# A change to a kernel

A Trainium2 kernel in raw Bass. Each change is traced through the code before it is run; then its result is given, and at the end why.

## The inputs

From the reference program:

~~~python
D_MODEL = 1024
BATCH = 1
SEQ = 512
DEPTH = 1
DEC_BATCH = 1
DEC_SEQ = 32
PAST_LEN = 256
CHUNK = 64
N_META = 16
D_CONV = D_MODEL
CONV_K = 31
N_HEADS = 16
HEAD_DIM = D_MODEL // N_HEADS
D_ATTN = N_HEADS * HEAD_DIM
D_FF = 4 * D_MODEL
Q_BLOCK = 128
EPS = 1e-6
ATTN_SCALE = HEAD_DIM ** -0.5
OFF_Q = 2 * D_CONV
OFF_K = OFF_Q + D_ATTN
OFF_V = OFF_K + D_ATTN
OFF_G = OFF_V + D_ATTN
D_IN = OFF_G + 2 * D_MODEL
kernel_name = "stickbreak_conformer_hybrid_step"
_drawn_inputs = setup_inputs
def setup_inputs(seed: int = 0) -> dict:
    key = jax.random.key(seed)
    ks = jax.random.split(key, 20)
    nrm = jax.random.normal
    f32 = jnp.float32
    return {
        "x_prompt": nrm(ks[0], (BATCH, SEQ, D_MODEL), f32),
        "x_sample": nrm(ks[1], (DEC_BATCH, DEC_SEQ, D_MODEL), f32),
        "cache_k": nrm(ks[2], (DEPTH, DEC_BATCH, PAST_LEN, N_HEADS, HEAD_DIM), f32),
        "cache_v": nrm(ks[3], (DEPTH, DEC_BATCH, PAST_LEN, N_HEADS, HEAD_DIM), f32),
        "cache_conv": 0.5 * nrm(ks[4], (DEPTH, DEC_BATCH, CONV_K - 1, D_CONV), f32),
        "meta": nrm(ks[5], (N_META, D_MODEL), f32),
        "g_mix": 1.0 + 0.1 * nrm(ks[6], (DEPTH, D_MODEL), f32),
        "w_in": nrm(ks[7], (DEPTH, D_MODEL, D_IN), f32) * D_MODEL ** -0.5,
        "w_dw": nrm(ks[8], (DEPTH, CONV_K, D_CONV), f32) * CONV_K ** -0.5,
        "b_dw": 0.02 * nrm(ks[9], (DEPTH, D_CONV), f32),
        "g_ln_conv": 1.0 + 0.1 * nrm(ks[10], (DEPTH, D_CONV), f32),
        "b_ln_conv": 0.02 * nrm(ks[11], (DEPTH, D_CONV), f32),
        "w_pw2": nrm(ks[12], (DEPTH, D_CONV, D_MODEL), f32) * D_CONV ** -0.5,
        "w_out": nrm(ks[13], (DEPTH, D_MODEL, D_MODEL), f32) * D_MODEL ** -0.5,
        "g_mlp": 1.0 + 0.1 * nrm(ks[14], (DEPTH, D_MODEL), f32),
        "w_up": nrm(ks[15], (DEPTH, D_MODEL, D_FF), f32) * D_MODEL ** -0.5,
        "w_down": nrm(ks[16], (DEPTH, D_FF, D_MODEL), f32) * D_FF ** -0.5,
        "g_final": 1.0 + 0.1 * nrm(ks[17], (D_MODEL,), f32),
    }
def setup_inputs(seed=0):
    import zlib
    import numpy as np
    out = dict(_drawn_inputs(seed))
    spreads = {}
    factors = {'b_dw': 4.637, 'b_ln_conv': 8.0}
    for name, (base, spread) in spreads.items():
        noise = np.random.default_rng([zlib.crc32(name.encode()), seed]).standard_normal(out[name].shape)
        drawn = base * np.exp(spread * noise) if base else spread * noise
        out[name] = __import__('jax').numpy.asarray(drawn.astype(out[name].dtype))
    for name, factor in factors.items():
        out[name] = (out[name] * factor).astype(out[name].dtype)
    return out
~~~

## The kernel

This version passes the check below. Parts that the changes do not touch are left out, as marked.

~~~python
from contextlib import ExitStack
import concourse.bass as bass
from concourse import mybir
P = 128
ACT = mybir.ActivationFunctionType
ALU = mybir.AluOpType
F32 = mybir.dt.float32
F32R = mybir.dt.float32r
BF16 = mybir.dt.bfloat16
D = 1024
KC = D // P
HEADS, HD = 16, 64
META, SEQ, DEC = 16, 512, 32
PAST = 256
TAPS = 31
PAD = TAPS - 1
FF = 4 * D
EPS = 1e-6
TOK = META + SEQ + DEC
OUTTOK = SEQ + DEC
HALF, HALFO = TOK // 2, OUTTOK // 2
KEYS = 5 * P
NEG = -1e30
LOOP_UNITS = 6
N_LOOP = KC * LOOP_UNITS
RING_LOOP, RING = 3, 4
# ... lines 27 to 37 stand in the diff
S_CACHE0, S_CACHE1, S_OWN = (2, 272), (2, 448), (1, 416)
BANKS = (0, 2, 1)
BANK_COLS = (512, 448, 480)
S_PV = 448
def build(nc, x_prompt, x_sample, cache_k, cache_v, cache_conv, meta, g_mix, w_in, w_dw, b_dw,
# ... lines 43 to 48 left out
    win_v = weight(w_in[0], "in")
# ... lines 50 to 57 left out
    nkp, nvp, nks, nvs = rows(new_k_prompt), rows(new_v_prompt), rows(new_k_sample), rows(new_v_sample)
    ncp = new_conv_prompt[0, 0].rearrange("t (n c) -> t n c", c=P)
    ncs = new_conv_sample[0, 0].rearrange("t (n c) -> t n c", c=P)
    with ExitStack() as ctx:
        def sb(name, shape, dt=F32, where=ctx):
            return where.enter_context(nc.sbuf_tensor(name, shape, dt))
        def sem(name):
            return ctx.enter_context(nc.semaphore(name))
        w_raw = sb("w_raw", [P, RING, KC, P])
# ... lines 67 to 71 left out
        ident = sb("ident", [P, P])
# ... lines 73 to 79 left out
        neg_diag = sb("neg_diag", [P, P], BF16)
        neg_last = sb("neg_last", [P, N_LAST], BF16)
        cw = sb("cw", [P, KC, PAD + TAPS])
        vecs = sb("vecs", [P, 6 * KC])
# ... lines 84 to 89 stand in the diff
        SUMS = 704
        def ring_end(buf):
            return buf[:, RING_LOOP].rearrange("p k c -> p (k c)")[:, 0:SUMS]
        sums, sums_hi, sums_lo = ring_end(w_raw), ring_end(w_hi), ring_end(w_lo)
# ... lines 94 to 96 left out
        late = ExitStack()
        u_hi = sb("u_hi", [P, KC, OUTTOK], F32R, where=late)
        u_lo = sb("u_lo", [P, KC, OUTTOK], F32R, where=late)
        late.close()
# ... lines 101 to 104 left out
        loop = ExitStack()
        vT = sb("vT", [P, KEYS], where=loop)
        ck_tok = sb("ck_tok", [P, 2, P], where=loop)
# ... lines 108 to 114 left out
        qT = sb("qT", [P, OUTTOK], where=loop)
        ckT = sb("ckT", [P, 2 * P], where=loop)
        a_sb = sb("a_sb", [P, TOK], where=loop)
# ... lines 118 to 123 left out
        kT = sb("kT", [P, KEYS], where=loop)
        v_tok = sb("v_tok", [P, 5, P], where=loop)
        k_tok = sb("k_tok", [P, 5, P], where=loop)
        glu_tok = sb("glu_tok", [92, P], where=loop)
        cv_tok = sb("cv_tok", [P, 2, P], where=loop)
        CTX_CACHE = PAD + META + SEQ
        CTX_S = CTX_CACHE + PAD
        CONV_COLS = CTX_S + DEC - META - PAD
        conv_in = sb("conv_in", [P, CTX_S + DEC], where=loop)
        acc = sb("acc", [P, 2, CONV_COLS], where=loop)
# ... lines 134 to 139 stand in the diff
        part = sb("part", [P, 2, OUTTOK], where=post)
        sum_sq = sb("sum_sq", [P, OUTTOK], where=post)
        rows_back = ExitStack()
        y_tok = sb("y_tok", [P, 5, D], where=rows_back)
        rows_back.close()
        s_hi = sb("s_hi", [P, KC, OUTTOK], F32R, where=post)
        s_lo = sb("s_lo", [P, KC, OUTTOK], F32R, where=post)
        post.close()
        mid.close()
        dense = ctx.enter_context(nc.psum_tensor("dense", [P, 2, 2, 512], F32))
        z = ctx.enter_context(nc.psum_tensor("z", [P, 3, 512], F32))
        pv = ctx.enter_context(nc.psum_tensor("pv", [P, 512], F32))
        x_loaded = [sem(f"x_loaded{t}") for t in range(X_TILES)]
        rows_loaded = sem("rows_loaded")
        raw_loop = [sem(f"raw_loop{n}") for n in range(LOOP_UNITS)]
        raw_post = [sem(f"raw_post{n}") for n in range(4)]
        ck_loaded, cv_loaded = sem("ck_loaded"), sem("cv_loaded")
        hi_done, lo_done = sem("hi_done"), sem("lo_done")
        tile_done = sem("tile_done")
        emptied = [sem("emptied0"), sem("emptied1")]
        consts, mats = sem("consts"), sem("mats")
        rows_turned, rows_kept = sem("rows_turned"), sem("rows_kept")
        sq_done, root_done, diag_done, spread = (sem(n) for n in ("sq_done", "root_done", "diag_done", "spread"))
        sums_step, sums_done, sumshi_done = sem("sums_step"), sem("sums_done"), sem("sumshi_done")
        eps_set, mean_kept = sem("eps_set"), sem("mean_kept")
# ... lines 165 to 171 stand in the diff
        q_kept, ckT_kept, k_kept, v_kept = sem("q_kept"), sem("ckT_kept"), sem("k_kept"), sem("v_kept")
        vtok_kept, ktok_kept, glutok_kept = sem("vtok_kept"), sem("ktok_kept"), sem("glutok_kept")
        z_scored, abs_done, exp_done, log_done = sem("z_scored"), sem("abs_done"), sem("exp_done"), sem("log_done")
        sp_done, sphi_done, splo_done = sem("sp_done"), sem("sphi_done"), sem("splo_done")
        cum_done, prob_done, pv_done = sem("cum_done"), sem("prob_done"), sem("pv_done")
        mix_s_done, mix_done, gates_done = sem("mix_s_done"), sem("mix_done"), sem("gates_done")
        kv_out = sem("kv_out")
        sumy_done, mean_done, centred, ysq_done, ssum_done = (sem(n) for n in ("sumy_done", "mean_done", "centred", "ysq_done", "ssum_done"))
        var_done, u_done, silu_done, s_ready = (sem(n) for n in ("var_done", "u_done", "silu_done", "s_ready"))
        m_done, mhi_done, m_ready = (sem(n) for n in ("m_done", "mhi_done", "m_ready"))
        x2sq_done, x2sum_done, ss2_done = (sem(n) for n in ("x2sq_done", "x2sum_done", "ss2_done"))
        h2_ready, u32_done, uhi_done, u_ready = (sem(n) for n in ("h2_ready", "u32_done", "uhi_done", "u_ready"))
        fin_done = sem("fin_done")
        xg_done, turned, half_kept = sem("xg_done"), sem("turned"), sem("half_kept")
        y_by_dve, y_by_act, y_out = sem("y_by_dve"), sem("y_by_act"), sem("y_out")
        zeroed = sem("zeroed")
        POOL_LOWS = (3, 5, 7)
        def lows_before(k):
            by_pool = sum(c < k for c in POOL_LOWS)
# ... lines 191 to 197 stand in the diff
            return dense[:, slot, :, 0:half]
        def cols2(ap, half):
            return ap.rearrange("p (h c) -> p h c", c=half)
        block = ctx.enter_context(nc.Block())
        @block.sync
        def _(sync):
            for t, dst, src in ((0, x_tok[0:META, 0, :], meta), (0, x_tok[META:P, 0, :], xp[0:P - META]),
                                (1, x_tok[:, 1, :], xp[P - META:2 * P - META]), (2, x_tok[:, 2, :], xp[2 * P - META:3 * P - META]),
                                (3, x_tok[:, 3, :], xp[3 * P - META:4 * P - META]),
                                (4, x_tok[0:META, 4, :], xp[4 * P - META:SEQ]), (4, x_tok[META:META + DEC, 4, :], xs)):
                sync.dma_start(dst, src).then_inc(x_loaded[t], 16)
# ... lines 209 to 211 left out
            sync.dma_start(cw_rows[0:PAD, :], cache_conv[0, 0]).then_inc(rows_loaded, 16)
            sync.dma_start(cw_rows[PAD:, :], w_dw[0]).then_inc(rows_loaded, 16)
            BASE = [2 * KC, 3 * KC, 4 * KC, 0, KC, 6 * KC]
            def loads(i, first):
                for u in range(LOOP_UNITS):
                    if not (first and u < RING_LOOP):
                        sync.wait_ge(lo_done, LOOP_UNITS * i + u - 2)
                    sync.dma_start(w_raw[:, u % RING_LOOP], win_v[:, :, bass.ds(BASE[u] + i, 1), :].rearrange("p k n c -> p k (n c)")).then_inc(raw_loop[u], 16)
                    if u == 0:
                        if not first:
                            sync.wait_ge(ckT_kept, i)
                        sync.dma_start(ck_tok[:], ck_v[:, :, bass.ds(i, 1), :].rearrange("p t n c -> p t (n c)")).then_inc(ck_loaded, 16)
                    if u == 5:
                        if not first:
                            sync.wait_ge(pv_done, 2 * i)
                        sync.dma_start(cv_tok[:], cv_v[:, :, bass.ds(i, 1), :].rearrange("p t n c -> p t (n c)")).then_inc(cv_loaded, 16)
            loads(0, True)
            with sync.Fori(1, KC) as i:
                loads(i, False)
            for n in range(4):
# ... lines 232 to 238 stand in the diff
                    sync.dma_start(w_raw[:, n], view(n)).then_inc(raw_post[n], 16)
            load_group(1, lambda n: win_v[:, :, 5 * KC + 4 + n, :])
            for first_group, view in ((2, wpw_v), (4, wout_v)):
                with sync.Fori(0, 2) as j:
# ... lines 243 to 309 left out
        def _(pe):
            def claim(slot, n):
                pe.wait_ge(emptied[slot], n)
            def passes(wslot, slot, m_hi, m_lo, c0, half, k):
                for n, (w, m) in enumerate(((w_hi, m_hi), (w_hi, m_lo), (w_lo, m_hi))):
                    for h in range(2):
                        mm = nc.tensor.matmul(dense[:, slot, h, 0:half], w[:, wslot, k, :], m[:, k, c0 + h * half:c0 + (h + 1) * half],
                                              start=(k == 0 and n == 0), stop=(k == KC - 1 and n == 2))
                return mm
            def dense_unit(wslot, slot, m_hi, m_lo, c0, half, chunk_ready=None):
                for k in range(KC):
                    if chunk_ready is not None:
                        pe.wait_ge(chunk_ready[0], chunk_ready[1] + k)
                    mm = passes(wslot, slot, m_hi, m_lo, c0, half, k)
# ... lines 324 to 328 left out
            for t in range(X_TILES):
# ... lines 330 to 333 left out
                for k in range(KC):
                    mm = nc.tensor.transpose(dense[:, t % 2, k // 4, (k % 4) * P:(k % 4) * P + n], x_tok[0:n, t, k * P:(k + 1) * P], ident[0:n, 0:n])
                mm.then_inc(tile_done, 1)
            pe.wait_ge(rows_loaded, 16 * 8)
            for k in range(KC):
                nc.tensor.transpose(z[:, 0, k * 61:(k + 1) * 61], cw_rows[:, k * P:(k + 1) * P], ident[0:61, 0:61])
            nc.tensor.transpose(z[:, 1, 0:6 * KC], vec_rows[:], ident[0:6 * KC, 0:6 * KC]).then_inc(rows_turned, 1)
            for t in range(X_TILES):
                n = P if t < 4 else META + DEC
                pe.wait_ge(diag_done, t + 1)
                dst = z[:, 2, t * P:(t + 1) * P] if t < 4 else pv[:, 0:n]
                mm = nc.tensor.matmul(dst, ones[0:n, :], diag[0:n, t, 0:n], start=(t in (0, 4)), stop=True, skip_group_check=True)
            mm.then_inc(spread, 1)
            pe.wait_ge(mats, 6)
            def scores(i, hh, first=False):
# ... lines 349 to 373 stand in the diff
            def cumulate(head):
                pe.wait_ge(splo_done, 4 * head + 4)
                def add(m, dst, n, parts, src):
                    for part_ in parts:
                        mm = nc.tensor.matmul(z[:, dst[0], dst[1]:dst[1] + n], m[:], part_[src], start=False, stop=False, skip_group_check=True)
                    return mm
                def own(m, dst, n, src):
                    return add(m, dst, n, (sp_hi, sp_lo), (slice(None), src[0], slice(src[1], src[1] + n)))
                def summed(m, dst, n, src):
                    return add(m, dst, n, (sums_hi, sums_lo), (slice(None), src))
# ... lines 384 to 394 left out
            def values(i, hh, first=False):
                r = slice(hh * HD, (hh + 1) * HD)
                head = 2 * i + hh
                if hh == 0:
                    pe.wait_ge(vtok_kept, i + 1)
                    pe.wait_ge(cv_loaded, 16 * (i + 1))
                    if not first:
                        pe.wait_ge(mix_done, i)
                pe.wait_ge(prob_done, 3 * head + 3)
                for n, (bank, off, cols, q0) in enumerate(KT):
                    nc.tensor.matmul(pv[r, q0:SEQ], v_tok[:, n, r], prob[:, bank, off:off + cols], start=(n == 0), stop=False, skip_group_check=True)
                nc.tensor.matmul(pv[r, SEQ - META:SEQ], v_tok[:, 4, r], prob[:, LAST[0], LAST[1]:LAST[1] + META], start=False, stop=True, skip_group_check=True)
                for n, ((bank, off), v) in enumerate(((S_CACHE0, cv_tok[:, 0, r]), (S_CACHE1, cv_tok[:, 1, r]), (S_OWN, v_tok[:, 4, r]))):
                    mm = nc.tensor.matmul(z[r, 1, S_PV:S_PV + DEC], v, prob[:, bank, off:off + DEC], start=(n == 0), stop=(n == 2), skip_group_check=True)
                mm.then_inc(pv_done, 1)
            def turn_back(src, slot):
# ... lines 411 to 427 stand in the diff
                    pe.wait_ge(lo_done, LOOP_UNITS * i + u + 1)
                    dense_unit(u % RING_LOOP, slot, r_hi, r_lo, META if out_only else 0, HALFO if out_only else HALF)
                if first:
                    for u in range(2):
                        claim(u, X_EMPTIED[u])
                    for k in range(KC):
                        by_dve, by_pool = lows_before(k + 1)
                        if k in POOL_LOWS:
                            pe.wait_ge(r_ready_pool, by_pool)
# ... lines 437 to 440 left out
                        q_end = passes(0, 0, r_hi, r_lo, META, HALFO, k)
                        if k == KC - 1:
                            q_end.then_inc(tile_done, 1)
                        if k == 0:
# ... lines 445 to 475 stand in the diff
            def unit(g, n, m_hi, m_lo, ready=None):
                pe.wait_ge(lo_done, N_LOOP + 4 * g + n + 1)
                claim(n % 2, X_EMPTIED[n % 2] + 2 * g + n // 2)
                dense_unit(n, n % 2, m_hi, m_lo, 0, HALFO, ready)
            def group(g, m_hi, m_lo, ready=None):
                for n in range(4):
                    unit(g, n, m_hi, m_lo, ready)
            def gate_conv(f):
                pe.wait_ge(lo_done, N_LOOP + f + 1)
                if f >= 2:
                    claim(f % 2, X_EMPTIED[f % 2] + f // 2)
# ... lines 487 to 493 stand in the diff
            values(KC - 1, 1)
            gate_conv(2)
            gate_conv(3)
            pe.wait_ge(sumy_done, KC)
            for h in range(2):
                mm = nc.tensor.matmul(z[:, h, 0:HALFO], ones[:], sum_y[:, h * HALFO:(h + 1) * HALFO], start=True, stop=True)
            mm.then_inc(mean_done, 1)
# ... lines 501 to 503 left out
            for h in range(2):
                mm = nc.tensor.matmul(z[:, h, 0:HALFO], ones[:], sum_sq[:, h * HALFO:(h + 1) * HALFO], start=True, stop=True)
            mm.then_inc(var_done, 1)
# ... lines 507 to 515 left out
            for h in range(2):
                mm = nc.tensor.matmul(z[:, h, 0:HALFO], ones[:], n32[:, 1, h * HALFO:(h + 1) * HALFO], start=True, stop=True)
# ... lines 518 to 520 left out
            def tokens_back(f):
# ... lines 522 to 524 left out
                for t in range(4):
                    dst = pv if t == 3 else z[:, t]
                    mm = nc.tensor.transpose(dst[:, (f % 4) * P:(f % 4 + 1) * P], xT[:, f, META + t * P:META + (t + 1) * P], ident[:])
# ... lines 528 to 551 left out
            for t in range(5):
                n = P if t < 4 else DEC
                mm = nc.tensor.matmul(dense[0:n, 1, 0, t:t + 1], n32[:, 1, t * P:t * P + n], ones[:, 0:1], start=(t == 0), stop=True, skip_group_check=True)
            mm.then_inc(ss2_done, 1)
        @block.scalar
        def _(act):
            def high(s, raw_sem, raw_count, free_tile):
                act.wait_ge(raw_sem, raw_count)
                if free_tile is not None:
                    act.wait_ge(tile_done, free_tile)
                nc.scalar.activation(w_hi[:, s], w_raw[:, s], ACT.Copy).then_inc(hi_done, 1)
# ... lines 563 to 579 left out
            nc.scalar.activation(cw[:].rearrange("p k r -> p (k r)"), z[:, 0, 0:KC * 61], ACT.Copy).then_inc(rows_kept, 1)
            act.wait_ge(spread, 1)
            nc.scalar.activation(rstd[:, 0:4 * P], z[:, 2], ACT.Copy)
            nc.scalar.activation(rstd[:, 4 * P:], pv[:, 0:TOK - 4 * P], ACT.Copy).then_inc(rstd_done, 1)
            def inverse_root(psum_sem, count, step, cols, half):
                act.wait_ge(psum_sem, count)
                nc.scalar.activation(cols2(rstd[:, 0:cols], half), z[:, 0:2, 0:half], ACT.Ln, scale=1.0 / D, bias=eps_col[:, 0:1]).then_inc(ln_step, 1)
                act.wait_ge(ln_step, step)
                nc.scalar.activation(rstd[:, 0:cols], rstd[:, 0:cols], ACT.Exp, scale=-0.5).then_inc(rstd_done, 1)
            def split_high(n, cols, ready, ready_count, dst, done):
                act.wait_ge(ready, ready_count)
                nc.scalar.activation(dst, n32[:, n % 2, 0:cols], ACT.Copy).then_inc(done, 1)
# ... lines 592 to 597 stand in the diff
                act.wait_ge(s_abs, count)
# ... lines 599 to 605 stand in the diff
                    nc.scalar.activation(ez[:, b, 0:c], z[:, b, 0:c], ACT.Abs).then_inc(abs_done, 1)
                def e(n):
                    b, c = BANKS[n], BANK_COLS[BANKS[n]]
                    act.wait_ge(abs_done, 3 * head + n + 1)
                    nc.scalar.activation(ez[:, b, 0:c], ez[:, b, 0:c], ACT.Exp, scale=-1.0).then_inc(exp_done, 1)
                def l(n):
                    b, c = BANKS[n], BANK_COLS[BANKS[n]]
                    act.wait_ge(exp_done, 3 * head + n + 1)
                    nc.scalar.activation(ez[:, b, 0:c], ez[:, b, 0:c], ACT.Ln, bias=1.0).then_inc(log_done, 1)
                def h(n):
                    b, c = BANKS[n], BANK_COLS[BANKS[n]]
                    act.wait_ge(sp_done, 3 * head + n + 1)
                    nc.scalar.activation(sp_hi[:, b, 0:c], sp[:, b, 0:c], ACT.Copy).then_inc(sphi_done, 1)
                def hs(_):
# ... lines 620 to 625 stand in the diff
                for b in BANKS:
                    c = BANK_COLS[b]
                    nc.scalar.activation(prob[:, b, 0:c], z[:, b, 0:c], ACT.Exp).then_inc(prob_done, 1)
            def rows_out(buf, prompt, sample, i):
                n = bass.ds(i, 1)
# ... lines 631 to 650 stand in the diff
                act.dma_start(ncs[:, bass.ds(i, 1), :].rearrange("t n c -> t (n c)"), glu_tok[92 - PAD:92, :]).then_inc(kv_out, 16)
# ... lines 652 to 703 stand in the diff
                        high_post(g, n)
                    body(n)
            def gate_conv(f, func):
                act.wait_ge(tile_done, FIRST_POST + f + 1)
                nc.scalar.activation(cols2(gate_c[:, f, :], HALFO), psum2(f % 2, HALFO), func).then_inc(emptied[f % 2], 1)
# ... lines 709 to 714 left out
            def silu(ks):
                for k in ks:
                    act.wait_ge(u_done, k + 1)
# ... lines 718 to 727 stand in the diff
            gate_conv(0, ACT.Sigmoid)
            high_post(0, 2)
            gate_conv(1, ACT.Sigmoid)
            high_post(0, 3)
            gate_conv(2, ACT.Sigmoid)
            high_post(1, 0)
            gate_conv(3, ACT.Sigmoid)
            high_post(1, 1)
# ... lines 736 to 821 left out
        def _(dve):
# ... lines 823 to 850 left out
            def conv(i, taps):
                for k in taps:
                    src, w, dst = conv_in[:, META + k:META + k + CONV_COLS], cw_cur[:, PAD + k:PAD + k + 1], acc[:, k % 2, :]
                    if k < 2:
                        nc.vector.tensor_scalar(dst, src, w, None, ALU.mult).then_inc(tap_done, 1)
                    else:
                        dve.wait_ge(tap_done, TAPS * i + k - 1)
                        nc.vector.scalar_tensor_tensor(dst, src, w, dst, ALU.mult, ALU.add).then_inc(tap_done, 1)
            def gate_mix(i):
# ... lines 860 to 862 left out
                nc.vector.tensor_tensor(mixed_cur[:, SEQ:], z[:, 1, S_PV:S_PV + DEC], gate_a[:, SEQ:], ALU.mult).then_inc(mix_s_done, 1)
                nc.vector.tensor_tensor(mixed_cur[:, 0:SEQ], pv[:], gate_a[:, 0:SEQ], ALU.mult).then_inc(mix_done, 1)
            def attn_gate(i):
                dve.wait_ge(ga_ln, i + 1)
                nc.vector.scalar_tensor_tensor(cols2(gate_a[:], HALFO), psum2(1, HALFO), 0.0, cols2(gate_a[:], HALFO), ALU.min, ALU.subtract).then_inc(ga_log, 1)
            def conv_end(i):
                y_cur = yconv[:, bass.ds(i, 1), :].rearrange("p n c -> p (n c)")
                dve.wait_ge(tap_done, TAPS * (i + 1))
                nc.vector.scalar_tensor_tensor(y_cur[:, 0:SEQ], acc[:, 0, 0:SEQ], bdw_cur[:, 0:1], acc[:, 1, 0:SEQ], ALU.add, ALU.add)
# ... lines 872 to 878 stand in the diff
                    if not first:
                        conv(prev, CONV[n])
                def softplus_sum(head, n):
                    b, c = BANKS[n], BANK_COLS[BANKS[n]]
                    dve.wait_ge(log_done, 3 * head + n + 1)
                    nc.vector.scalar_tensor_tensor(sp[:, b, 0:c], z[:, b, 0:c], 0.0, ez[:, b, 0:c], ALU.max, ALU.add).then_inc(sp_done, 1)
                def softplus_low(head, n):
                    b, c = BANKS[n], BANK_COLS[BANKS[n]]
                    dve.wait_ge(sphi_done, 3 * head + n + 1)
                    nc.vector.tensor_tensor(sp_lo[:, b, 0:c], sp[:, b, 0:c], sp_hi[:, b, 0:c].bitcast(F32), ALU.subtract).then_inc(splo_done, 1)
                n1, n2, n3 = (KT[j][2] for j in (1, 2, 3))
                o3 = KT[3][1]
                def tile_sums(head):
                    dve.wait_ge(sp_done, 3 * head + 3)
                    nc.vector.tensor_copy(sums[:, S2.start:S2.start + n2 - n3], sp[:, 2, 0:n2 - n3])
                    nc.vector.tensor_tensor(sums[:, S2.stop - n3:S2.stop], sp[:, 2, n2 - n3:n2], sp[:, 2, o3:o3 + n3], ALU.add)
                    nc.vector.tensor_tensor(sums[:, CC], sp[:, 2, S_CACHE0[1]:S_CACHE0[1] + DEC], sp[:, 2, S_CACHE1[1]:S_CACHE1[1] + DEC], ALU.add)
                    nc.vector.tensor_copy(sums[:, 0:n1 - n2], sp[:, 1, 0:n1 - n2]).then_inc(sums_step, 1)
                    dve.wait_ge(sums_step, 2 * head + 1)
                    last = sums[:, S2.stop - META:S2.stop]
                    nc.vector.tensor_tensor(last, last, sp[:, 1, LAST[1]:LAST[1] + META], ALU.add).then_inc(sums_step, 1)
                    dve.wait_ge(sums_step, 2 * head + 2)
                    nc.vector.tensor_tensor(sums[:, n1 - n2:n1], sp[:, 1, n1 - n2:n1], sums[:, S2], ALU.add).then_inc(sums_done, 1)
                def sums_low(head):
                    dve.wait_ge(sumshi_done, head + 1)
                    nc.vector.tensor_tensor(sums_lo, sums, sums_hi.bitcast(F32), ALU.subtract).then_inc(splo_done, 1)
                def keep_keys(t, slot, dst, kept):
# ... lines 906 to 931 stand in the diff
                nc.vector.tensor_copy(cw_cur[:], cw[:, n, :].rearrange("p n c -> p (n c)"))
                nc.vector.tensor_copy(bdw_cur[:], vecs[:, bass.ds(B_DW * KC + i, 1)])
                nc.vector.tensor_copy(conv_in[:, CTX_CACHE:CTX_S], cw[:, n, 0:PAD].rearrange("p n c -> p (n c)")).then_inc(cur_done, 1)
                dve.wait_ge(gb_ln, i + 1)
                nc.vector.scalar_tensor_tensor(cols2(gate_b[:], HALF), psum2(0, HALF), 0.0, cols2(gate_b[:], HALF), ALU.min, ALU.subtract).then_inc(gb_log, 1)
                dve.wait_ge(gb_done, i + 1)
                nc.vector.tensor_tensor(conv_in[:, PAD:CTX_CACHE], a_sb[:, 0:META + SEQ], gate_b[:, 0:META + SEQ], ALU.mult)
# ... lines 939 to 948 stand in the diff
                sums_low(2 * i + 1)
# ... lines 950 to 957 stand in the diff
            dve.wait_ge(mean_done, 1)
            nc.vector.tensor_scalar(cols2(rstd[:, 0:OUTTOK], HALFO), z[:, 0:2, 0:HALFO], 1.0 / D, None, ALU.mult).then_inc(mean_kept, 1)
            dve.wait_ge(mean_kept, 1)
            nc.vector.memset(sum_sq[:], 0.0).then_inc(mean_kept, 1)
            dve.wait_ge(mean_kept, 2)
            for k in range(KC + 1):
                if k < KC:
                    nc.vector.tensor_tensor(yconv[:, k, :], yconv[:, k, :], rstd[:, 0:OUTTOK], ALU.subtract).then_inc(centred, 1)
# ... lines 966 to 1011 left out
            def up(g, g0, n, half):
                f = 4 * (g - g0) + n
                U = 2 * KC * ((g0 - 6) // 8) + f
                tile_n = FIRST_POST + 4 * g + n + 1
# ... lines 1016 to 1071 left out
~~~

## The check

Each version is built for the chip and then run in the instruction-level simulator with its race detector on. The run must end, and the outputs must be finite and agree with the reference within bounds. A version can fail by a data race, a semaphore race, a deadlock, NaN or inf, wrong values, a read of memory that it has not written, or a refusal by the build. The simulator fills memory that was never written with NaN and refuses most reads of bytes that still belong to an earlier tile.

## Change 1, to the kernel above

~~~diff
--- before.py
+++ after.py
@@ -27,11 +27,11 @@
 GROUPS_PER_STAGE = KC // 4
 ROUNDS = 4
 N_GROUPS = (3 + 2 * ROUNDS) * GROUPS_PER_STAGE
-T_K, T_V, T_A, T_VT, T_B, T_G, T_Q_NEXT, T_KT = range(1, 9)
+T_Q, T_K, T_KC, T_V, T_VT, T_A, T_B, T_G = range(8)
 LOOP_TILES = 8
 X_TILES = 5
 X_EMPTIED = (3, 2)
-FIRST_POST = X_TILES + KC * LOOP_TILES
+FIRST_POST = X_TILES + KC * LOOP_TILES + 1
 WARM_UP = 16
 KT = [(0, 0, 512, 0), (1, 0, 400, 112), (2, 0, 272, 240), (2, 304, 144, 368)]
 LAST, N_LAST = (1, 400), META + DEC
@@ -84,6 +84,10 @@
         eps_col = sb("eps_col", [P, 1])
         rstd_tok = sb("rstd_tok", [P, 5])
         rstd = sb("rstd", [P, TOK])
+        keys = ExitStack()
+        k_hi = sb("k_hi", [P, TOK], F32R, where=keys)
+        k_lo = sb("k_lo", [P, TOK], F32R, where=keys)
+        keys.close()
         n32 = sb("n32", [P, 2, TOK])
         sq = n32[:].rearrange("p a c -> p (a c)")[:, 0:D]
         S1, S2, CC = slice(0, 400), slice(400, 672), slice(672, 704)
@@ -134,6 +138,8 @@
         cw_cur = sb("cw_cur", [P, PAD + TAPS], where=loop)
         bdw_cur = sb("bdw_cur", [P, 1], where=loop)
         gate_a = sb("gate_a", [P, OUTTOK], where=loop)
+        q_hi = sb("q_hi", [P, OUTTOK], F32R, where=loop)
+        q_lo = sb("q_lo", [P, OUTTOK], F32R, where=loop)
         loop.close()
         post = ExitStack()
         gate_c = sb("gate_c", [P, KC, OUTTOK], where=post)
@@ -165,7 +171,7 @@
         ln_step, rstd_done = sem("ln_step"), sem("rstd_done")
         n32_done, nhi_done, r_ready = sem("n32_done"), sem("nhi_done"), sem("r_ready")
         cur_done = sem("cur_done")
-        ck_turned, r_ready_pool = sem("ck_turned"), sem("r_ready_pool")
+        r_ready_pool, qhi_done, khi_done = sem("r_ready_pool"), sem("qhi_done"), sem("khi_done")
         a_kept, gb_abs, gb_exp, gb_ln, gb_log, gb_done = (sem(n) for n in ("a_kept", "gb_abs", "gb_exp", "gb_ln", "gb_log", "gb_done"))
         ga_abs, ga_exp, ga_ln, ga_log, ga_done = (sem(n) for n in ("ga_abs", "ga_exp", "ga_ln", "ga_log", "ga_done"))
         glu_done, tap_done, y_done = sem("glu_done"), sem("tap_done"), sem("y_done")
@@ -191,7 +197,7 @@
             return k - by_pool, by_pool
         def tile(i, t):
             return X_TILES + LOOP_TILES * i + t
-        UNIT_TILE = (T_Q_NEXT - LOOP_TILES, T_K, T_V, T_A, T_B, T_G)
+        UNIT_TILE = (T_Q, T_K, T_V, T_A, T_B, T_G)
         def emptied_at(g, n):
             return X_EMPTIED[n % 2] + 2 * g + n // 2 + 1
         def psum2(slot, half):
@@ -232,7 +238,7 @@
                 sync.wait_ge(lo_done, N_LOOP + n - 2)
                 if n == RING_LOOP:
                     sync.wait_ge(splo_done, 4 * HEADS)
-                sync.dma_start(w_raw[:, n], win_v[:, :, 5 * KC + n, :]).then_inc(raw_loop[n] if n < 2 else raw_post[n], 16)
+                sync.dma_start(w_raw[:, n], win_v[:, :, 5 * KC + n, :]).then_inc(raw_loop[n] if n < RING_LOOP else raw_post[n], 16)
             def load_group(g, view):
                 for n in range(4):
                     sync.wait_ge(lo_done, N_LOOP + 4 * g + n - 3)
@@ -349,25 +355,28 @@
                 r = slice(hh * HD, (hh + 1) * HD)
                 if hh == 0:
                     pe.wait_ge(ckT_kept, i + 1)
+                    pe.wait_ge(q_kept, i + 1)
+                    pe.wait_ge(k_kept, i + 1)
                 def score(bank, off, keys, q0, q1, start=False):
                     return nc.tensor.matmul(z[:, bank, off:off + q1 - q0], keys, qT[r, q0:q1], start=start, stop=False, skip_group_check=True)
+                def score_split(bank, off, j, q0, start=False):
+                    for n, (kp, qp) in enumerate(((k_hi, q_hi), (k_hi, q_lo), (k_lo, q_hi))):
+                        nc.tensor.matmul(z[:, bank, off:off + SEQ - q0], kp[r, j * P:(j + 1) * P], qp[r, q0:SEQ], start=(start and n == 0), stop=False, skip_group_check=True)
                 def mask(bank, off, m):
                     return nc.tensor.matmul(z[:, bank, off:off + m.shape[1]], ident_b[:], m, start=False, stop=False, skip_group_check=True)
                 score(*S_CACHE0, ckT[r, 0:P], SEQ, OUTTOK, start=True)
                 score(*S_CACHE1, ckT[r, P:2 * P], SEQ, OUTTOK)
-                if hh == 0:
-                    pe.wait_ge(k_kept, 2 * (i + 1))
-                score(0, 0, kT[r, 0:P], 0, SEQ, start=True)
+                score_split(0, 0, 0, 0, start=True)
                 mask(0, 0, neg_diag[:, META:P]).then_inc(z_scored, 1)
                 for j in (2, 3):
                     bank, off, _, q0 = KT[j]
-                    score(bank, off, kT[r, j * P:(j + 1) * P], q0, SEQ)
+                    score_split(bank, off, j, q0)
                     mm = mask(bank, off, neg_diag[:])
                 mm.then_inc(z_scored, 1)
                 if hh == 0 and not first:
                     pe.wait_ge(mix_s_done, i)
                 bank, off, _, q0 = KT[1]
-                score(bank, off, kT[r, P:2 * P], q0, SEQ, start=True)
+                score_split(bank, off, 1, q0, start=True)
                 mask(bank, off, neg_diag[:])
                 score(*LAST, kT[r, 4 * P:5 * P], SEQ - META, OUTTOK)
                 mask(*LAST, neg_last[:]).then_inc(z_scored, 1)
@@ -411,17 +420,15 @@
                 for t in range(5):
                     mm = nc.tensor.transpose(dense[:, slot, t // 4, (t % 4) * P:(t % 4 + 1) * P], src[:, t * P:(t + 1) * P], ident[:])
                 return mm
-            def keys_back(i):
-                pe.wait_ge(ga_log, i + 1)
+            def keys_back(i, slot):
                 pe.wait_ge(glu_done, i + 1)
-                turn_back(kT, 1)
-                nc.tensor.transpose(dense[0:92, 1, 1, P:2 * P], conv_in[:, CTX_CACHE - PAD:CTX_S + DEC], ident[:]).then_inc(tile_done, 1)
+                turn_back(kT, slot)
+                return nc.tensor.transpose(dense[0:92, slot, 1, P:2 * P], conv_in[:, CTX_CACHE - PAD:CTX_S + DEC], ident[:])
             def cache_keys(i):
-                pe.wait_ge(q_kept, i + 1)
                 pe.wait_ge(ck_loaded, 16 * (i + 1))
                 for t in range(2):
-                    mm = nc.tensor.transpose(dense[:, 0, 0, t * P:(t + 1) * P], ck_tok[:, t, :], ident[:])
-                mm.then_inc(ck_turned, 1)
+                    mm = nc.tensor.transpose(dense[:, 0, 1, (2 + t) * P:(3 + t) * P], ck_tok[:, t, :], ident[:])
+                return mm
             def turn(i, prev=None):
                 first = prev is None
                 def unit(u, slot, out_only=False):
@@ -445,31 +452,34 @@
                             pe.wait_ge(lo_done, 2)
                         k_end = passes(1, 1, r_hi, r_lo, 0, HALF, k)
                     k_end.then_inc(tile_done, 1)
-                    cache_keys(i)
                 else:
                     pe.wait_ge(gb_log, i)
                     unit(0, 0, True)
-                    keys_back(prev)
+                    pe.wait_ge(ga_log, i)
+                    unit(1, 1)
+                pe.wait_ge(q_kept, i + 1)
+                if not first:
+                    keys_back(prev, 0)
+                cache_keys(i).then_inc(tile_done, 1)
+                if not first:
                     cumulate(2 * i - 1)
-                    cache_keys(i)
-                    pe.wait_ge(ktok_kept, i)
-                    unit(1, 1)
+                pe.wait_ge(k_kept, i + 1)
+                unit(2, 1)
                 if not first:
                     values(prev, 1)
                 scores(i, 0, first)
-                pe.wait_ge(k_kept, 2 * (i + 1))
-                unit(2, 1)
-                pe.wait_ge(ckT_kept, i + 1)
-                unit(3, 0)
+                if not first:
+                    pe.wait_ge(ktok_kept, i)
+                pe.wait_ge(v_kept, i + 1)
+                turn_back(vT, 0).then_inc(tile_done, 1)
+                unit(3, 1)
+                pe.wait_ge(vtok_kept, i + 1)
+                unit(4, 0)
                 cumulate(2 * i)
-                pe.wait_ge(v_kept, i + 1)
-                turn_back(vT, 1).then_inc(tile_done, 1)
                 pe.wait_ge(a_kept, i + 1)
-                unit(4, 0)
+                unit(5, 1, True)
                 values(i, 0, first)
                 scores(i, 1)
-                pe.wait_ge(vtok_kept, i + 1)
-                unit(5, 1, True)
             turn(0)
             with pe.Fori(0, KC - 1) as before:
                 turn(before + 1, before)
@@ -487,7 +497,8 @@
                 dense_unit(f % RING, f % 2, r_hi, r_lo, META, HALFO)
             pe.wait_ge(gb_log, KC)
             gate_conv(0)
-            keys_back(KC - 1)
+            pe.wait_ge(ga_log, KC)
+            keys_back(KC - 1, 1).then_inc(tile_done, 1)
             cumulate(2 * KC - 1)
             pe.wait_ge(ktok_kept, KC)
             gate_conv(1)
@@ -592,6 +603,7 @@
             high(1, raw_loop[1], 16, None)
             for k in range(KC):
                 split_high(k, TOK, n32_done, k + 1, r_hi[:, k, :], nhi_done)
+            high(2, raw_loop[2], 16, None)
             def log_sigmoid_parts(src, dst, half, tile_n, s_abs, s_exp, s_ln, count):
                 act.wait_ge(tile_done, tile_n)
                 nc.scalar.activation(cols2(dst, half), src, ACT.Abs).then_inc(s_abs, 1)
@@ -599,7 +611,7 @@
                 nc.scalar.activation(dst, dst, ACT.Exp, scale=-1.0).then_inc(s_exp, 1)
                 act.wait_ge(s_exp, count)
                 nc.scalar.activation(dst, dst, ACT.Ln, bias=1.0).then_inc(s_ln, 1)
-            def softplus_logs(head):
+            def softplus_logs(head, between=None):
                 def a(n):
                     b, c = BANKS[n], BANK_COLS[BANKS[n]]
                     act.wait_ge(z_scored, 3 * head + n + 1)
@@ -620,6 +632,8 @@
                     act.wait_ge(sums_done, head + 1)
                     nc.scalar.activation(sums_hi, sums, ACT.Copy).then_inc(sumshi_done, 1)
                 for step, n in ((a, 0), (a, 1), (e, 0), (a, 2), (e, 1), (l, 0), (e, 2), (l, 1), (l, 2), (h, 0), (h, 1), (h, 2), (hs, 0)):
+                    if step is h and n == 0 and between is not None:
+                        between()
                     step(n)
             def probabilities(head):
                 act.wait_ge(cum_done, head + 1)
@@ -631,20 +645,19 @@
                 act.dma_start(prompt[0:4 * P, n, :].rearrange("(t p) n c -> p t (n c)", p=P), buf[:, 0:4, :]).then_inc(kv_out, 16)
                 act.dma_start(prompt[4 * P:4 * P + META, n, :].rearrange("t n c -> t (n c)"), buf[0:META, 4, :]).then_inc(kv_out, 16)
                 act.dma_start(sample[:, n, :].rearrange("t n c -> t (n c)"), buf[META:META + DEC, 4, :]).then_inc(kv_out, 16)
-            def unturn(tile_n, dst):
+            def unturn(tile_n, dst, slot):
                 act.wait_ge(tile_done, tile_n)
-                nc.scalar.activation(dst[:, 0:4, :].rearrange("p t c -> p (t c)"), dense[:, 1, 0, :], ACT.Copy)
-                return nc.scalar.activation(dst[:, 4, :], dense[:, 1, 1, 0:P], ACT.Copy)
+                nc.scalar.activation(dst[:, 0:4, :].rearrange("p t c -> p (t c)"), dense[:, slot, 0, :], ACT.Copy)
+                return nc.scalar.activation(dst[:, 4, :], dense[:, slot, 1, 0:P], ACT.Copy)
             def attn_gate(i):
                 log_sigmoid_parts(psum2(1, HALFO), gate_a[:], HALFO, tile(i, T_G) + 1, ga_abs, ga_exp, ga_ln, i + 1)
             def attn_gate_end(i):
                 act.wait_ge(ga_log, i + 1)
                 nc.scalar.activation(gate_a[:], gate_a[:], ACT.Exp).then_inc(ga_done, 1)
-            def keys_out(i, wait):
-                if wait:
-                    act.wait_ge(kv_out, 16 * (8 * i + 3))
-                unturn(tile(i, T_KT) + 1, k_tok)
-                nc.scalar.activation(glu_tok[:], dense[0:92, 1, 1, P:2 * P], ACT.Copy).then_inc(ktok_kept, 1)
+            def keys_out(i, tile_n, slot):
+                act.wait_ge(kv_out, 16 * (8 * i + 3))
+                unturn(tile_n, k_tok, slot)
+                nc.scalar.activation(glu_tok[:], dense[0:92, slot, 1, P:2 * P], ACT.Copy).then_inc(ktok_kept, 1)
                 act.wait_ge(ktok_kept, i + 1)
                 rows_out(k_tok, nkp, nks, i)
                 act.dma_start(ncp[:, bass.ds(i, 1), :].rearrange("t n c -> t (n c)"), glu_tok[0:PAD, :]).then_inc(kv_out, 16)
@@ -652,52 +665,45 @@
             def turn(i, prev=None):
                 first = prev is None
                 def high_ahead(u):
-                    before = u - RING_LOOP
-                    if before < 0:
-                        free = None if first else tile(prev, UNIT_TILE[before + LOOP_UNITS]) + 1
-                    else:
-                        free = X_TILES + 1 if first and before == 0 else tile(i, UNIT_TILE[before]) + 1
+                    free = tile(i, UNIT_TILE[u - RING_LOOP]) + 1
                     high(u % RING_LOOP, raw_loop[u % LOOP_UNITS], 16 * (i + 1 + u // LOOP_UNITS), free)
+                act.wait_ge(tile_done, tile(i, T_Q) + 1)
+                nc.scalar.activation(cols2(q_hi[:], HALFO), psum2(0, HALFO), ACT.Copy, scale=HD ** -0.5)
+                nc.scalar.activation(cols2(qT[:], HALFO), psum2(0, HALFO), ACT.Copy, scale=HD ** -0.5).then_inc(qhi_done, 1)
+                high_ahead(3)
+                act.wait_ge(tile_done, tile(i, T_K) + 1)
+                nc.scalar.activation(cols2(k_hi[:], HALF), psum2(1, HALF), ACT.Copy).then_inc(khi_done, 1)
+                high_ahead(4)
+                act.wait_ge(tile_done, tile(i, T_KC) + 1)
+                nc.scalar.activation(ckT[:], dense[:, 0, 1, 2 * P:4 * P], ACT.Copy).then_inc(ckT_kept, 1)
                 if not first:
-                    attn_gate(prev)
-                high_ahead(2)
-                act.wait_ge(tile_done, X_TILES + 1 if first else tile(prev, T_Q_NEXT) + 1)
-                nc.scalar.activation(cols2(qT[:], HALFO), psum2(0, HALFO), ACT.Copy, scale=HD ** -0.5).then_inc(q_kept, 1)
-                if not first:
-                    attn_gate_end(prev)
-                high_ahead(3)
-                if not first:
-                    keys_out(prev, True)
+                    keys_out(prev, tile(i, T_KC) + 1, 0)
                     probabilities(2 * i - 1)
-                    act.wait_ge(ck_turned, i + 1)
-                    nc.scalar.activation(ckT[:], dense[:, 0, 0, 0:2 * P], ACT.Copy).then_inc(ckT_kept, 1)
-                act.wait_ge(tile_done, tile(i, T_K) + 1)
-                nc.scalar.activation(kT[:, HALF:TOK], dense[:, 1, 1, 0:HALF], ACT.Copy).then_inc(k_kept, 1)
-                if first:
-                    act.wait_ge(ck_turned, 1)
-                    nc.scalar.activation(ckT[:], dense[:, 0, 0, 0:2 * P], ACT.Copy).then_inc(ckT_kept, 1)
-                high_ahead(4)
-                softplus_logs(2 * i)
                 high_ahead(5)
+                def values_out():
+                    if not first:
+                        act.wait_ge(kv_out, 16 * 8 * i)
+                    unturn(tile(i, T_VT) + 1, v_tok, 0).then_inc(vtok_kept, 1)
+                    act.wait_ge(vtok_kept, i + 1)
+                    rows_out(v_tok, nvp, nvs, i)
+                softplus_logs(2 * i, values_out)
                 act.wait_ge(tile_done, tile(i, T_A) + 1)
-                nc.scalar.activation(cols2(a_sb[:], HALF), psum2(0, HALF), ACT.Copy).then_inc(a_kept, 1)
+                nc.scalar.activation(cols2(a_sb[:], HALF), psum2(1, HALF), ACT.Copy).then_inc(a_kept, 1)
                 high_ahead(6)
-                probabilities(2 * i)
-                if not first:
-                    act.wait_ge(kv_out, 16 * 8 * i)
-                unturn(tile(i, T_VT) + 1, v_tok).then_inc(vtok_kept, 1)
-                act.wait_ge(vtok_kept, i + 1)
-                rows_out(v_tok, nvp, nvs, i)
                 log_sigmoid_parts(psum2(0, HALF), gate_b[:], HALF, tile(i, T_B) + 1, gb_abs, gb_exp, gb_ln, i + 1)
                 high_ahead(7)
                 act.wait_ge(gb_log, i + 1)
                 nc.scalar.activation(gate_b[:], gate_b[:], ACT.Exp).then_inc(gb_done, 1)
+                probabilities(2 * i)
+                attn_gate(i)
+                high_ahead(8)
+                attn_gate_end(i)
                 softplus_logs(2 * i + 1)
             turn(0)
             with act.Fori(0, KC - 1) as before:
                 turn(before + 1, before)
             def high_post(g, n):
-                high((n + 2) % RING, raw_post[(n + 2) % RING], 16 * (g + 1), FIRST_POST + 4 * g + n - 1)
+                high((n + 2) % RING, raw_post[(n + 2) % RING], 16 * g if n == 0 else 16 * (g + 1), FIRST_POST + 4 * g + n - 1)
             def post_group(g, body, last=False):
                 for n in range(4):
                     if not (last and n >= 2):
@@ -718,10 +724,7 @@
                     nc.scalar.activation(n32[:, k % 2, 0:OUTTOK], yconv[:, k, :], ACT.Silu, bias=vec(B_LN, k)).then_inc(silu_done, 1)
                     act.wait_ge(silu_done, k + 1)
                     nc.scalar.activation(s_hi[:, k, :], n32[:, k % 2, 0:OUTTOK], ACT.Copy).then_inc(nhi_done, 1)
-            high_post(0, 0)
-            attn_gate(KC - 1)
-            attn_gate_end(KC - 1)
-            keys_out(KC - 1, True)
+            keys_out(KC - 1, FIRST_POST + 1, 1)
             probabilities(2 * KC - 1)
             high_post(0, 1)
             act.preload_act_table_set("sigmoid_and_others")
@@ -872,7 +875,7 @@
                 nc.vector.scalar_tensor_tensor(y_cur[:, SEQ:], acc[:, 0, CONV_COLS - DEC:], bdw_cur[:, 0:1], acc[:, 1, CONV_COLS - DEC:], ALU.add, ALU.add).then_inc(y_done, 1)
                 dve.wait_ge(y_done, i + 1)
                 nc.vector.tensor_tensor(sum_y[:], sum_y[:], y_cur, ALU.add).then_inc(sumy_done, 1)
-            CONV = [range(0, 2), range(2, 4), range(4, 7), range(7, 18), range(18, 22), range(22, 23), range(23, 24), range(24, TAPS)]
+            CONV = [range(a, b) for a, b in ((0, 8), (8, 11), (11, 12), (12, 13), (13, 16), (16, 24), (24, 27), (27, 28), (28, 29), (29, TAPS))]
             def turn(i, prev=None):
                 first = prev is None
                 def conv_before(n):
@@ -906,26 +909,28 @@
                     dve.wait_ge(tile_done, tile(i, t) + 1)
                     nc.vector.tensor_copy(cols2(dst[:, 0:TOK], HALF), psum2(slot, HALF))
                     nc.vector.tensor_copy(dst[:, TOK:TOK + META], dense[:, slot, 0, 0:META]).then_inc(kept, 1)
-                if not first:
-                    attn_gate(prev)
-                conv_before(2)
-                conv_before(3)
-                dve.wait_ge(tile_done, tile(i, T_K) + 1)
-                nc.vector.tensor_copy(kT[:, 0:HALF], dense[:, 1, 0, 0:HALF])
+                dve.wait_ge(qhi_done, i + 1)
+                nc.vector.scalar_tensor_tensor(cols2(q_lo[:], HALFO), psum2(0, HALFO), HD ** -0.5, cols2(q_hi[:].bitcast(F32), HALFO), ALU.mult, ALU.subtract).then_inc(q_kept, 1)
+                conv_before(4)
+                dve.wait_ge(khi_done, i + 1)
+                nc.vector.tensor_tensor(cols2(k_lo[:], HALF), psum2(1, HALF), cols2(k_hi[:].bitcast(F32), HALF), ALU.subtract)
+                dve.wait_ge(tile_done, tile(i, T_KC) + 1)
+                nc.vector.tensor_copy(cols2(kT[:, 0:TOK], HALF), psum2(1, HALF))
                 nc.vector.tensor_copy(kT[:, TOK:TOK + META], dense[:, 1, 0, 0:META]).then_inc(k_kept, 1)
+                conv_before(5)
+                keep_keys(T_V, 1, vT, v_kept)
                 if not first:
                     gate_mix(prev)
-                conv_before(4)
+                conv_before(6)
                 for n in range(3):
                     softplus_sum(2 * i, n)
                     if n < 2:
-                        conv_before(5 + n)
+                        conv_before(7 + n)
                 tile_sums(2 * i)
                 for n in range(3):
                     softplus_low(2 * i, n)
                 sums_low(2 * i)
-                keep_keys(T_V, 1, vT, v_kept)
-                conv_before(7)
+                conv_before(9)
                 if not first:
                     conv_end(prev)
                 n = bass.ds(i, 1)
@@ -939,10 +944,13 @@
                 nc.vector.tensor_tensor(conv_in[:, CTX_S:], a_sb[:, META + SEQ:], gate_b[:, META + SEQ:], ALU.mult).then_inc(glu_done, 1)
                 dve.wait_ge(glu_done, i + 1)
                 dve.wait_ge(cur_done, i + 1)
+                conv(i, CONV[0])
+                attn_gate(i)
+                conv(i, CONV[1])
                 for n in range(3):
+                    softplus_sum(2 * i + 1, n)
                     if n < 2:
-                        conv(i, CONV[n])
-                    softplus_sum(2 * i + 1, n)
+                        conv(i, CONV[2 + n])
                 tile_sums(2 * i + 1)
                 for n in range(3):
                     softplus_low(2 * i + 1, n)
@@ -950,8 +958,7 @@
             turn(0)
             with dve.Fori(0, KC - 1) as before:
                 turn(before + 1, before)
-            attn_gate(KC - 1)
-            for taps in CONV[2:]:
+            for taps in CONV[4:]:
                 conv(KC - 1, taps)
             gate_mix(KC - 1)
             conv_end(KC - 1)
~~~

### Trace

1. Hunks in order.
- Constants: tile names become `T_Q..T_G = range(8)`, and `FIRST_POST` becomes 5+64+1 = 70.
- `k_hi`, `k_lo` [P,560] F32R go on a closed stack just before `n32` [P,2,560], so they share its bytes.
- `q_hi`, `q_lo` are added to `loop`.
- Semaphores: `ck_turned` goes; `qhi_done`, `khi_done` come. `UNIT_TILE[0]` becomes `T_Q`.
- sync: post tile n=2 now increments `raw_loop[2]`.
- PE: split scores, `keys_back(i, slot)`, `cache_keys` in dense[0] bank 1 cols 256:512, and a new turn order and tail.
- ACT: early `high(2)`, `values_out` inside softplus, `high_ahead` 3..8, new `high_post` counts.
- DVE: `q_lo`, `k_lo`, the whole `kT`, new `CONV` ranges, `attn_gate(i)` inside its own turn.

2. Tile numbers. Turn 0 on PE: `q_end` makes `tile_done` 6, `k_end` 7, `cache_keys` 8, unit 2 9, `turn_back` 10, unit 3 11, unit 4 12, unit 5 13. The names Q,K,KC,V,VT,A,B,G are 0..7, and `tile(0,t)+1` gives 6..13. Turn 7 ends at 69. In the tail `gate_conv(0)` makes 70, `keys_back(...).then_inc` 71 and `gate_conv(1)` 72. `keys_out(KC - 1, FIRST_POST + 1, 1)` waits for 71, and ACT's `gate_conv(f)` waits for 71+f. All agree. The increment inside `dense_unit` is in left-out lines.

3. Weight ring. Do the highs match loads and releases? Highs 0,1,2 come first, then each turn does 3..8. `high_ahead(3)` in turn 0 uses slot 0, waits for `raw_loop[3]` 16 and tile 6, the end of Q. `high_ahead(8)` uses slot 2, `raw_loop[2]` at 16(i+2), free at T_G. In turn 7 that count is 144, the eight loop loads plus the post load that now increments `raw_loop[2]`. `raw_post[2]` thus starts at group 1, and `16 * g if n == 0` gives 16 there. `raw_post[3]` still gets its group 0 load, so `high_post(0, 1)` at 16 is right. `high_post(0, 1)` overwrites `sums_hi`, but ACT first passes `probabilities(15)`, which waits for `cum_done`. `high_post(1,0)` frees at 73, `gate_conv(2)`. The ring agrees.

4. Do sync's loads block? Turn i's u=3 waits for `lo_done` 6i+1, the low of unit 6i, whose high was the previous turn's `high_ahead(6)`. Load u=0 of the next turn waits for 6i+4 and then `ckT_kept` i+1, both early. Load u=5 waits for `pv_done` 2i, produced by `values(prev, 1)`, and only later units need the next loads. The low writers are left out. Nothing here circles.

5. Dense slot 0 in a middle turn. Unit 4's data is released by `gb_log`, then Q is written. ACT reads it twice and increments `qhi_done`; DVE waits for that before `q_lo`, so the two engines never read the bank together. PE waits for `q_kept`, then `keys_back(prev, 0)` fills bank 0, bank 1 cols 0:128 and cols 128:256, with `cache_keys` at 256:512, no overlap. ACT reads all of it after T_KC. `turn_back(vT, 0)` waits for `ktok_kept` i, which follows ACT's reads; in turn 0 `scores` has waited for `ckT_kept`. Unit 4 waits for `vtok_kept`.

6. Dense slot 1: `ga_log` i precedes unit 1; ACT reads `k_hi`, DVE waits for `khi_done`, then reads for `k_lo` and `kT`; `k_kept` precedes unit 2, `v_kept` unit 3, `a_kept` unit 5. In the tail `ga_log` KC precedes `keys_back(KC - 1, 1)`, and `ktok_kept` KC precedes `gate_conv(1)`. No bank is shared at once.

7. Is the alias with `n32` safe? ACT writes `k_hi` only after `tile_done` 7, when PE has consumed every `r_hi`/`r_lo` chunk under the ready waits, so their `n32` reads are finished. On the way out, `silu` writes `n32` after ACT has passed `z_scored` of head 15. Inside the loop no printed line touches `n32`.

8. Overwrites of operands. New `q_hi`, `qT`, `q_lo` follow T_Q of turn i, which PE issues after `scores(prev, 1)`; the Trainium skill's TensorE page states that matmuls complete in program order. `k_hi`/`k_lo` follow T_K likewise. `kT` is rewritten after T_KC, so after `keys_back(prev)` has read it. `conv_in` is rewritten by DVE later than its T_KC wait. `v_tok` is rewritten after T_VT, which PE issues after `values(prev, 1)`.

9. `gate_a` is more delicate. Unit 5 now precedes `values(i, 0)` and its `mix_done` wait, so T_G does not release `gate_a` from `gate_mix(prev)` through that wait. Does ACT's Abs overwrite it early? ACT reaches `attn_gate(i)` after `softplus_logs(2 * i)`, whose `h` waits for `sp_done` 6i+1 and beyond, increments issued on DVE after `gate_mix(prev)`. The Trainium skill's PSUM page calls VectorE's queue strict FIFO; for finishing order there is also `probabilities(2 * i)`, behind `cum_done`, behind `splo_done` 8i+4, several DVE instructions and cross-engine round trips later. The mix is finished by then.

10. Circular waits. PE's `scores(i, 0)` needs `mix_s_done` i: DVE reaches `gate_mix(prev)` after `keep_keys`, needing T_V and `pv_done` 2i, both earlier on PE. `values(prev, 1)` needs `probabilities(2i-1)`, which ACT runs before `high_ahead(5)`; the latter's T_V does not depend on ACT beyond that. `values_out` waits for T_VT, needing `ktok_kept` and `v_kept`, both already produced, and it sits before `h`, after the logs that DVE needs. Unit 4 needs `vtok_kept`, then `cumulate(2 * i)` needs the low parts, which follow. ACT's T_A comes from unit 3, before that. DVE's `gb_ln` follows T_B, and `attn_gate(i)` needs T_G, after `a_kept`. No cycle.

11. `kv_out`: before `keys_out(i')` 8i'+3 transfers were issued, and the wait is 16(8i'+3). Before `values_out` in turn i there were 8i, matching `16 * 8 * i`. Every wait needs all transfers, so no partial count can meet it.

12. Convolution ranges cover 0..30 once. A turn runs 0,1,2,3 for its own i and 4,5,6,7,8,9 for the previous one; the tail runs `CONV[4:]`. The `TAPS * i + k - 1` waits hold in that order, and `conv_end(prev)` precedes the rewriting of `cw_cur` and `acc`.

13. Arithmetic and legality. `q_lo` = 0.125·psum − `q_hi`, with the same scale as `q_hi`; one PSUM input each for `q_lo` and `k_lo`. The three products leave only `k_lo`·`q_lo` out. Bank 2 tiles rely on S_CACHE0's start, banks 0 and 1 start on n=0 only. Keys 0:512 lie in `k_hi`'s 560 columns; the last tile keeps `kT` with `qT`. Width 512 is one bank.

14. Space grows by 4352 bytes in `loop`, which overlays `post`; part of `loop` is left out, so the total cannot be formed.

15. Nothing fails in the printed lines. The riskiest access is ACT's early overwrite of `gate_a`, closed by `act.wait_ge(sp_done, 3 * head + n + 1)` together with `cum_done`. The remaining doubt is SBUF space and left-out waits on the renumbered counts. The forecast is that the check will be passed.

Verdict before the run: it passes the check (chance of passing: 83 in 100).

### Result

The version passed the check.

## Why change 1 passed

A near version deadlocked:

~~~text
DeadlockException: Deadlock detected!
simulate(): machine quiescent with 43 timeline(s) still parked — deadlock:
  core 0 I-1849: parked on SemWait { wait: SyncWait { sync_type: semaphore, id: 122, ant_name: Some("emptied1"), wait_mode: sem_ge_imm, wait_value: Some(4), wait_reg: None }, receive_overhead_ns: 29 }
  core 0 I-1866: parked on DeviceA
~~~

From that version to this one:

~~~diff
--- before.py
+++ after.py
@@ -704,5 +704,5 @@
                 turn(before + 1, before)
             def high_post(g, n):
-                high((n + 2) % RING, raw_post[(n + 2) % RING], 16 * (g + 1), FIRST_POST + 4 * g + n - 1)
+                high((n + 2) % RING, raw_post[(n + 2) % RING], 16 * g if n == 0 else 16 * (g + 1), FIRST_POST + 4 * g + n - 1)
             def post_group(g, body, last=False):
                 for n in range(4):
~~~

The easiest break was bookkeeping at the end of the ring. The change moves post tile n=2 from `raw_post[2]` to `raw_loop[2]`, in `raw_loop[n] if n < RING_LOOP else raw_post[n]`. So `raw_post[2]` receives its first 16 only from group 1's load, while the other post semaphores still hold a group 0 load or are waited for as before. `high_post(1, 0)` is now the first reader of that semaphore, and `16 * g if n == 0` makes it wait for 16.

The near version waited for 32 there. The second 16 comes from group 2's n=2 load, which first needs `lo_done` at 48 + 8 + 2 - 3 = 55. That count includes the low part of group 1's n=2 tile, which needs the very high copy that is blocked. The cycle is closed in the code.

The message shows a wait for `emptied1` at 4. By `claim(f % 2, X_EMPTIED[f % 2] + f // 2)`, this is likely PE in `gate_conv(5)`, group 1's n=1 tile, whose call is left out, waiting for ACT to empty `gate_conv(3)`. ACT runs that only after `high_post(1, 0)`. The printed part of the message does not name ACT's own wait. The rule is the code's own count of increments; no skill page is needed.

The trace in hindsight. The forecast was right. Step 3 decided it: it follows tile n=2 to `raw_loop[2]`, counts 144 in turn 7, and finds that `raw_post[2]` starts at group 1, so 16 is the right wait in `high_post(1, 0)`. Step 15 names the overwrite of `gate_a` as the riskiest access; step 9 closes that, but the near failure lay in the counts of step 3. The low-part writers behind `lo_done`, and parts of the SBUF layout in step 14, rested on left-out lines. The pass settles the doubts about space and the renumbered counts for the build and the simulator; a run on a chip is not run.

To carry over. When a change sends one load of a ring to a different semaphore, recount every later wait on the old semaphore, since its count falls by one load. A wait left at the old count can demand a load that itself waits for the blocked step.
